# A change to a kernel

A Trainium2 kernel in raw Bass. Each change is traced through the code before it is run; then its result is given, and at the end why.

## The inputs

From the reference program:

~~~python
D_MODEL = 1024
BATCH = 1
SEQ = 128
DEPTH = 2
DEC_BATCH = 1
DEC_SEQ = 512
PAST_LEN = 128
GRID_W = 64
N_EVEN = (DEPTH + 1) // 2
N_ODD = DEPTH // 2
N_MOD = 6
RMS_EPS = 1e-6
ROPE_THETA = 10000.0
NEG_INF = -1e30
Q_BLOCK = 128
CONV_DIM = 512
CONV_W = 3
HEAD_DIM_B = 64
N_HEADS_B = 8
N_KV_B = 2
WINDOW = 128
BAND_BLOCK = 128
EVEN_IN = 3 * CONV_DIM + (N_HEADS_B + 2 * N_KV_B) * HEAD_DIM_B
EVEN_OUT = CONV_DIM + N_HEADS_B * HEAD_DIM_B
N_HEADS_C = 8
Q_LORA = 384
KV_LORA = 256
NOPE_C = 64
ROPE_C = 32
V_DIM_C = 64
MLA_SCALE = (NOPE_C + ROPE_C) ** -0.5
CHUNK = 128
N_GROUPS_D = 4
GROUP_DIM_D = 128
D_D = N_GROUPS_D * GROUP_DIM_D
ODD_IN = Q_LORA + KV_LORA + ROPE_C + 2 * D_D
ODD_OUT = N_HEADS_C * V_DIM_C + D_D
PEER_HEADS = 8
PEER_DK = 256
N_KEYS = 128
N_EXPERTS = N_KEYS * N_KEYS
PEER_TOPK = 16
PEER_BLOCK = 128
kernel_name = "hybrid_diffusion_prefix_step"
~~~

The reference program's inputs, by name, type and shape:

~~~text
x_prompt: float32 [1, 128, 1024]
x_sample: float32 [1, 512, 1024]
cache_attn_k: float32 [1, 1, 128, 2, 64]
cache_attn_v: float32 [1, 1, 128, 2, 64]
cache_mla_ckv: float32 [1, 1, 128, 256]
cache_mla_krope: float32 [1, 1, 128, 32]
c: float32 [1, 1024]
c_ctx: float32 [1024]
w_mod: float32 [2, 1024, 6144]
b_mod: float32 [2, 6144]
g_norm1: float32 [2, 1024]
g_norm2: float32 [2, 1024]
ev_w_in: float32 [1, 1024, 2304]
ev_conv_w: float32 [1, 3, 512]
ev_sink: float32 [1, 8]
ev_w_out: float32 [1, 1024, 1024]
od_w_in: float32 [1, 1024, 1696]
od_g_qnorm: float32 [1, 384]
od_w_uq: float32 [1, 384, 768]
od_g_kvnorm: float32 [1, 256]
od_w_ukv: float32 [1, 256, 1024]
od_g_sgu: float32 [1, 512]
od_w_spatial: float32 [1, 4, 128, 128]
od_b_spatial: float32 [1, 4, 128]
od_w_out: float32 [1, 1024, 1024]
peer_wq: float32 [2, 1024, 2048]
peer_subkeys: float32 [2, 8, 2, 128, 128]
peer_u: float32 [2, 16384, 1024]
peer_v: float32 [2, 16384, 1024]
g_final: float32 [1024]
~~~

## The kernel

This version passes the check below. Parts that the changes do not touch are left out, as marked.

~~~python
import concourse.bass as bass
from concourse import mybir
from contextlib import ExitStack
P = 128
D, KD = 1024, 8
NP_TOK, NL_TOK = 128, 512
T, NT = 640, 5
HALF = 320
NKEY, PICKS = 128, 128
NH = 8
EPS = 1e-6
SCALE_B, SCALE_C = 64.0 ** -0.5, 96.0 ** -0.5
SPLIT, FOUND = 8, 8
GROUP = 4
# ... lines 15 to 17 left out
    def add(layer, kind, n, made=1, size=1024, together=False):
# ... lines 19 to 41 left out
    slot, before, loads, had = [], [], [], {}
# ... lines 43 to 56 left out
def build(nc, a):
    F, R, U32, BF = mybir.dt.float32, mybir.dt.float32r, mybir.dt.uint32, mybir.dt.bfloat16
    ALU, ACT, AX = mybir.AluOpType, mybir.ActivationFunctionType, mybir.AxisListType
    ctx = ExitStack()
    with ctx:
# ... lines 62 to 65 left out
        def at(name, shape, off, dt=F):
            return nc.alloc_sbuf_tensor_at(name, shape, dt, offset=off)
# ... lines 68 to 102 left out
        sink = sb("sink", [P, NH])
# ... lines 104 to 106 left out
        ss = sb("ss", [P, 8])
        c_cols = sb("c_cols", [P, KD, 2])
        tok = sb("tok", [P, 1])
        tokens, asides = sb("tokens", [P, NT - 1]), sb("asides", [P, NT - 1])
        tmp_at = end[0]
        tmp = sb("tmp", [P, 2, T])
        rstd = sb("rstd", [P, T])
        picks = at("picks", [P, 3, NT, PICKS], tmp_at)
        a_out_at = end[0]
        a_out = sb("a_out", [P, 2, T])
        work = end[0]
        room = base + slab_bytes - work
        assert room >= 62464, room
        y = at("y", [P, KD, T], work)
        kT = at("kT", [P, 768], work + 20480)
        vt = at("vt", [P, 6, P], work + 23552)
        u_pad = at("u_pad", [P, 648], work + 26624)
        gate_c = at("gate_c", [P, T], work + 29216)
        conv = at("conv", [P, 642], work + 31776)
        s_sb = at("s_sb", [P, 4, 512], work + 36416)
        pt_sb = at("pt_sb", [P, 2, 512], work + 44608)
        vv = at("vv", [P, NT, 512], work + 20480)
        vt1 = at("vt1", [P, 6, 512], work + 20480)
        cq = at("cq", [P, 3, T], work + 32768)
        ckv = at("ckv", [P, 2, T], work + 40448)
        ckv_old = at("ckv_old", [P, 2, P], work + 45568)
        kr = at("kr", [32, T], work + 46592)
        kr_rope = at("kr_rope", [32, 2, NL_TOK], work + 49152)
        p_sb = at("p_sb", [P, 2, T], work + 46592)
        pt1 = at("pt1", [P, T], work + 51712)
        ws_t = at("ws_t", [P, 4, P], work)
        b_s = at("b_s", [1, 4, P], work + 2048)
        g_sgu = at("g_sgu", [P, 512], work + 4096)
        cq_hi = at("cq_hi", [P, 3, T], act_at, R)
        cq_lo = at("cq_lo", [P, 3, T], act_at + 7680, R)
        ckv_hi = at("ckv_hi", [P, 2, 768], act_at + 15360, R)
        ckv_lo = at("ckv_lo", [P, 2, 768], act_at + 21504, R)
        k_head = at("k_head", [96, 2, 768], act_at + 27648)
        q_head = at("q_head", [96, 2, T], act_at + 33792)
        c_all = at("c_all", [P, 2, D], work + 54272)
        w_mod = at("w_mod", [P, BY_DVE, D], act_at)
        w_mod0 = at("w_mod0", [P, FIRST_MOD - BY_DVE, D], work)
        w_mod_b = at("w_mod_b", [P, 2, D], work + 36416)
        w_mod_d = [at(f"w_mod_d{i}", [P, D], (work + 49152, tmp_at)[i]) for i in range(2)]
        w_mod_c = at("w_mod_c", [P, 3, D], work + 20480)
        w_mod_v = [at(f"w_mod_v{i}", [P, D], act_at + 32768 + 4096 * i) for i in range(2)]
        w_mod_u = at("w_mod_u", [P, 4, D], work + 16384)
        unread_u = at("unread_u", [P, 2, D], work + 32768)
        unread = at("unread", [P, D], a_out_at)
        scores = at("scores", [P, NT, 16, NKEY], work)
        subk = at("subk", [P, 16, NKEY], work + 40960)
        cand = at("cand", [P, NH, 16, 16], work + 40960)
        top_v = at("top_v", [P, 16, 16], work + 49152)
        top_i = at("top_i", [P, 16, 16], work + 50176, U32)
        top_f = at("top_f", [P, 16, 16], work + 51200)
        best = at("best", [P, NH, 16], work + 52224)
        place = at("place", [P, NH, 16], work + 52736, U32)
        part_i = at("part_i", [P, NH, 16], work + 53248, U32)
        part_f = at("part_f", [P, NH, 16], work + 53760)
        gate_v = at("gate_v", [P, NT - 1, PICKS], work + 8192)
        spot_i = at("spot_i", [P, NT - 1, PICKS], work + 10240, U32)
        spot, repeated = at("spot", [P, PICKS], work + 49152), at("repeated", [P, PICKS], work + 49664)
        aside, some = at("aside", [P, PICKS], work + 50176), at("some", [P, PICKS], work + 50688)
        same, same_g = at("same", [P, 16 * 112], work + 40960), at("same_g", [P, 16 * 112], work + 16384)
        zeros = [at(f"zeros{l}", [P, NL_TOK], work + (34368, 54272)[l]) for l in range(2)]
        ag = at("ag", [P, 4, 2, NL_TOK], work)
        p_his = at("p_his", [P, SPLIT, NL_TOK], act_at, R)
        p_los = at("p_los", [P, SPLIT, NL_TOK], act_at + 16384, R)
        found = at("found", [P, FOUND, D], work + 16384)
        total = at("total", [P, D], a_out_at)
        unread_v = at("unread_v", [P, D], tmp_at)
        where = at("where", [P, 2, PICKS], work + 45056)
        where_i = at("where_i", [P, 2, PICKS], rope_at, U32)
        pick_act = at("pick_act", [P, PICKS], rope_at + 1024)
        part_now = at("part_now", [P, 8], rope_at + 1536)
        p_out = [at("p_out0", [P, 512], mask_at), at("p_out1", [P, 512], rope_at + 2048)]
        l_out = [at(f"l_out{i}", [P, NL_TOK], a_out_at + 2048 * i) for i in range(2)]
        gate_d = [nc.dram_tensor(f"gate_d{l}", (SPOTS + NL_TOK * PICKS, 1), F, kind="Internal").ap() for l in range(2)]
        gate_rows = [t[0:SPOTS].rearrange("(c p t) o -> c p (t o)", c=NKEY, p=P) for t in gate_d]
        act_p = [nc.dram_tensor(f"act_p{l}", (NKEY * P * NP_TOK, 1), F, kind="Internal").ap() for l in range(2)]
        act_p_rows = [t.rearrange("(t e) o -> t (e o)", t=NP_TOK) for t in act_p]
        acc = [ctx.enter_context(nc.psum_tensor(f"acc{i}", [P, 2, 512], F)) for i in range(2)]
        aux = [ctx.enter_context(nc.psum_tensor(f"aux{i}", [P, 2, 512], F)) for i in range(2)]
        const_in = sem("const_in")
        const1_in, cache_in, cache1_in = sem("const1_in"), sem("cache_in"), sem("cache1_in")
        raw_in = [sem(f"raw_in{i}") for i in range(SPLIT)]
        hi_done, lo_done, slot_ready = sem("hi_done"), sem("lo_done"), sem("slot_ready")
        made = sem("made")
        taken = [sem(f"taken{i}") for i in range(2)]
        mod_in = [sem(f"mod_in{i}") for i in range(FIRST_MOD)]
        mod_b_in = [sem(f"mod_b_in{i}") for i in range(2)]
        mod_d_in = [sem(f"mod_d_in{i}") for i in range(2)]
        mod_c_in = [sem(f"mod_c_in{i}") for i in range(3)]
        x_in, ones_in, c_cols_in, c_ready = sem("x_in"), sem("ones_in"), sem("c_cols_in"), sem("c_ready")
        mod_pe_used = sem("mod_pe_used")
        mod_used, silu_ready = sem("mod_used"), sem("silu_ready")
        mod_v_in = [sem(f"mod_v_in{i}") for i in range(2)]
        mod_u_in, mod_u_used = [sem(f"mod_u_in{i}") for i in range(4)], sem("mod_u_used")
        mod_v_used, mod_v_sum, c_in = sem("mod_v_used"), sem("mod_v_sum"), sem("c_in")
        dve_step, modulated = sem("dve_step"), sem("modulated")
        sq_ready, sq_used = sem("sq_ready"), sem("sq_used")
        var_ready, rstd_ready = sem("var_ready"), sem("rstd_ready")
        h_ready, hi_ready, lo_ready = sem("h_ready"), sem("hi_ready"), sem("lo_ready")
        rope_done, rope_applied = sem("rope_done"), sem("rope_applied")
        s_done, s_read = sem("s_done"), sem("s_read")
        neg_ready, e_ready, p_ready = sem("neg_ready"), sem("e_ready"), sem("p_ready")
        pt_done, pt_ready, pv_done, pv_read = sem("pt_done"), sem("pt_ready"), sem("pv_done"), sem("pv_read")
        state_out = sem("state_out")
        mix_done, mix_read, vv_ready = sem("mix_done"), sem("mix_read"), sem("vv_ready")
        conv_ready, ss_ready, ss_inv, ss_root = sem("conv_ready"), sem("ss_ready"), sem("ss_inv"), sem("ss_root")
        lat_norm, lat_hi, lat_lo, kr_ready = sem("lat_norm"), sem("lat_hi"), sem("lat_lo"), sem("kr_ready")
        sc_done, sc_read = sem("sc_done"), sem("sc_read")
        subk_in = sem("subk_in")
        shifted, exp_done, picks_ready = sem("shifted"), sem("exp_done"), sem("picks_ready")
        zero_ready, zero_out = sem("zero_ready"), [sem(f"zero_out{l}") for l in range(2)]
        spots_ready, spots_out = sem("spots_ready"), [sem(f"spots_out{t}") for t in range(NT - 1)]
        a_st = [sem(f"a_stored{i}") for i in range(2)]
        ag_in = [sem(f"ag_in{i}") for i in range(4)]
        p_made, p_hi, p_lo = sem("p_made"), sem("p_hi"), sem("p_lo")
        v_done, v_taken, v_sum = sem("v_done"), sem("v_taken"), sem("v_sum")
        hi_v, lo_v, where_ready = sem("hi_v"), sem("lo_v"), sem("where_ready")
        found_in = [sem(f"found_in{i}") for i in range(FOUND)]
        act_in = [sem(f"act_in{i}") for i in range(2)]
        made_p, taken_p = sem("made_p"), sem("taken_p")
        p_st = [sem(f"p_stored{i}") for i in range(2)]
        part_ready, added, total_turned = sem("part_ready"), sem("added"), sem("total_turned")
        y_ready, y_out = sem("y_ready"), sem("y_out")
        block = ctx.enter_context(nc.Block())
        N_CONST, N_CONST1 = 10, 5
        MODS_U = 16
        MODS_AT = 14 * SPLIT
        MODS_LATE = 8
        MODS_B, MODS_D, MODS_C = range(16, 26), range(26, 32), range(32, 40)
# ... lines 240 to 249 stand in the diff
        UM = {l: product_at(l, "u") for l in range(2)}
        IN = {l: product_at(l, "in") for l in range(2)}
        DZV = product_at(1, "dzv")
        UKV, HEAD = product_at(1, "ukv_v"), product_at(1, "head")
        UC = {l: chunk_at(l, "u") for l in range(2)}
        VC = {l: chunk_at(l, "v") for l in range(2)}
        A_ALL = (NKEY // 2, NKEY // 2)
        BODIES = NKEY // SPLIT
        NUNIT = NT * NH
        OCTETS = PICKS // 8
        FOURS = NKEY // GROUP
        V_BANKS = [(b, h) for b in ("aux1", "aux0", "acc0", "acc1") for h in range(2)]
        ADDS = [("latent", k) for k in range(4)] + [("prompt", k) for k in range(4)] + \
               [(side, k) for k in range(4, KD) for side in ("latent", "prompt")]
        SQ = [0, 8, 16, 24, 27, 29, 37]
        CONV_FIRST, CONV_EVERY = 2, 3
        MIXED_AT = [34, 35, 36, 37, 38, 39, 40]
        UNITS0 = [(j, s, b) for j in range(4) for s in range(2) for b in range(NT)]
        def local(b):
            lo, hi = max(1, b - 1), min(4, b + 1)
            return lo + 1, hi - lo + 1
        def key_tiles(b):
            return [1] if b == 0 else [0] + [local(b)[0] + c for c in range(local(b)[1])]
        def s_bank(u):
            return aux[0][:, u % 2, :]
        def conv_done(v):
            c = CONV_FIRST + v // CONV_EVERY
            return c if v >= 0 and v % CONV_EVERY == CONV_EVERY - 1 and c < 12 else None
        def keys_of(b):
            return P if b == 0 else P + local(b)[1] * P
        def halves(t):
            return t.rearrange("p (h t) -> p h t", h=2)
        def wait(eng, s, value):
            if not isinstance(value, int) or value > 0:
                eng.wait_ge(s, value)
        def has_taken(eng, m):
            eng.wait_ge(taken[m % 2], m // 2 + 1)
        def split_by_pool(n):
            return n + 1 - SPLIT_BOTH * CHUNKS[n][0]
        def input_by_both(l, c):
            return SPLIT_BOTH * l + c - LATE + 1
        def value_by_both(l, c):
            return SPLIT_BOTH * l + NKEY - LATE + c + 1
        def last_use(n):
            layer, kind, i, size, first, past = CHUNKS[n]
            if kind == "v":
                return v_done, NKEY * layer + i + 1
            if kind == "u":
                return made_p, NKEY // GROUP * layer + i // GROUP + 1
            return made, past
        def v_bank(dt):
            name, h = V_BANKS[dt]
            return {"aux1": aux[1], "aux0": aux[0], "acc0": acc[0], "acc1": acc[1]}[name][:, h, :]
        def landing(slot, size=1024):
            return w_in[:, slot, 0:size]
        def source(n):
            layer, kind, i, size = CHUNKS[n][:4]
            if kind in ("u", "v"):
                return a[kind][layer, i]
# ... lines 309 to 320 left out
        def _(sp):
            def load_chunk(n):
                if BEFORE[n] is not None:
# ... lines 324 to 333 left out
            for l in range(2):
# ... lines 335 to 359 left out
                def load_inputs(i, u):
                    if isinstance(i, int) and i == 0:
                        sp.wait_ge(*last_use(BEFORE[UC[l] + u]))
                    else:
                        sp.wait_ge(made_p, FOURS * l + u // GROUP - 1 + 2 * i)
# ... lines 365 to 394 left out
                for u in range(GROUP):
# ... lines 396 to 401 left out
                for u in range(GROUP):
                    load_ag(u, u)
                for u in range(GROUP, SPLIT):
# ... lines 405 to 411 left out
                for u in range(GROUP, SPLIT):
# ... lines 413 to 428 left out
        def _(pool):
# ... lines 430 to 438 left out
            def split_loop(l):
                first = UC[l]
                with pool.Fori(0, LATE // SPLIT) as i:
# ... lines 442 to 495 left out
        def _(pe):
# ... lines 497 to 537 left out
            def by_token(m, tiles, width, kt=KD, hi=a_hi, lo=a_lo, weights=None, ready=None):
# ... lines 539 to 542 left out
                if ready is not None:
                    order.sort(key=lambda jk: jk[1])
                for j, k in order:
                    if ready is not None and j == 0:
# ... lines 547 to 673 left out
            def experts(l):
# ... lines 675 to 682 left out
                def prompt_steps(g, first_slot, bank):
                    if l or not (isinstance(g, int) and g < 2):
                        pe.wait_ge(taken_p, FOURS * l + g - 1)
                    w, n = slice(first_slot, first_slot + GROUP), slice(0, P)
# ... lines 687 to 694 left out
                def four_chunks(c, i, far, split, split_value):
                    for j in range(GROUP + 1):
                        if j < GROUP:
# ... lines 698 to 700 left out
                        else:
                            steps = prompt_steps(c // GROUP + far // GROUP * i, c % SPLIT, c // GROUP % 2)
# ... lines 703 to 708 left out
                def early(i):
                    for c in (0, GROUP):
                        four_chunks(c, i, SPLIT, lo_done, by_pool)
                def late(i):
                    for c in (LATE, LATE + GROUP):
# ... lines 714 to 717 left out
                with pe.Fori(1, LATE // SPLIT) as i:
                    early(i)
                with pe.Fori(0, (NKEY - LATE) // SPLIT) as i:
# ... lines 721 to 746 left out
                values(BODIES - 1, past=GROUP)
                for u in range(GROUP, SPLIT):
                    chunk_ready(BODIES - 1, u)
                for dt in range(KD):
                    for u in range(GROUP, SPLIT):
# ... lines 752 to 839 left out
            for v in range(NUNIT):
                h, b = divmod(v, NT)
                if h + 1 < NH:
# ... lines 843 to 867 left out
        def _(act):
# ... lines 869 to 937 left out
            def store_zeros(l, n):
# ... lines 939 to 941 left out
                act.dma_start(gate_rows[l][keys].rearrange("e p t -> p e t"),
                              zeros[l][:].unsqueeze(1).to_broadcast([P, NKEY // ZEROS, NL_TOK]))\
                   .then_inc(zero_out[l], 16)
            for u in range(NUNIT + 4):
# ... lines 946 to 961 left out
                if conv_done(u - 3) is not None:
# ... lines 963 to 972 left out
                    if k == 0:
                        act.wait_ge(made, OUT[0])
                    if k < 4:
                        act.wait_ge(conv_ready, k + 1)
                    act.activation(a_hi[:, k, :], y[:, k, :], ACT.Copy).then_inc(hi_ready, 1)
            def out_and_route(l):
                act.wait_ge(pv_read, NUNIT * (l + 1))
                act.dma_start(subk[:], a["subk"][l]).then_inc(subk_in, 16)
                if l == 0:
                    act.wait_ge(conv_ready, 4)
                else:
                    act.wait_ge(mix_read, NT)
                act.wait_ge(made, OUT[l])
                for k in range(0 if l else KD - 1, KD):
                    act.activation(a_hi[:, k, :], y[:, k, :], ACT.Copy).then_inc(hi_ready, 1)
                if l == 0:
                    act.wait_ge(mod_used, MODS_D.stop - (FIRST_MOD - BY_DVE))
                squares(x, complete=lambda k: has_taken(act, OUT[l] + k))
                root()
                high(2 * l + 1)
                act.wait_ge(lo_ready, KD * (3 + 3 * l))
                for i in range(16):
                    m, n = WQ[l] + i, 16 * l + i
                    if i >= 2:
                        act.wait_ge(sc_done, n - 1)
                    take(m, halves(tmp[:, i % 2, :]), feature(m))
            def experts(l):
                def activation(slot, m0, made_value, stores, taken_value, c):
                    out = l_out[slot]
                    act.wait_ge(made, made_value)
                    wait(act, a_st[slot], 16 * stores)
                    act.activation(out[:], acc[0][:, m0 % 2, :], ACT.Gelu_apprx_tanh).then_inc(taken[m0 % 2], 1)
                    act.wait_ge(taken[m0 % 2], taken_value)
                    act.dma_start(a["act_s"][l, bass.ds(c, 1), :, P:T].rearrange("o p n -> (o p) n"), out[:])\
                       .then_inc(a_st[slot], 16)
                def prompt(g, k):
                    act.wait_ge(made_p, FOURS * l + g + 1)
                    if not (isinstance(g, int) and g < 2 and l == 0):
                        act.wait_ge(p_st[k], 16 * (FOURS // 2) * l + 8 * (g - k))
                    act.activation(p_out[k][:], acc[1][:, k, :], ACT.Gelu_apprx_tanh).then_inc(taken_p, 1)
                    act.wait_ge(taken_p, FOURS * l + g + 1)
                    act.dma_start(act_p_rows[l][:, bass.ds(4 * P * g, 4 * P)], p_out[k][:]).then_inc(p_st[k], 16)
                def high_u(c, i):
                    act.wait_ge(raw_in[c % SPLIT], 16 * LOADS[UC[l] + c % SPLIT] + 16 * (c // SPLIT) + 16 * i)
                    act.activation(w_hi[:, c % SPLIT, :], landing(c % SPLIT), ACT.Copy).then_inc(hi_v, 1)
                def group(g, i, splits):
                    for j in range(GROUP):
                        c = GROUP * g + j
                        m0 = UM[l] + c
                        activation(c % 2, m0, m0 + 1 + SPLIT * i, A_ALL[c % 2] * l + c // 2 + 4 * i,
                                   m0 // 2 + 1 + 4 * i, SPLIT * i + c)
                        if splits:
                            for k in ((), (0,), (1,), (2, 3))[j]:
                                high_u(GROUP * (g + 1) + k, i)
                    prompt(g + 2 * i, g % 2)
                def exponentials(n):
                    act.wait_ge(shifted, NT * l + n + 1)
                    gate_in = picks[:, 2, ROUTED[n], :]
                    act.activation(gate_in, gate_in, ACT.Exp).then_inc(exp_done, 1)
                def bodies(first, past):
# ... lines 1033 to 1043 stand in the diff
                group(30, 0, True)
                def high_v(i, u):
                    slot = u
                    act.wait_ge(raw_in[slot], 16 * LOADS[VC[l] + u] + 16 * i)
                    act.activation(w_hi[:, slot, :], landing(slot), ACT.Copy).then_inc(hi_v, 1)
                def high_p(i, u):
                    n = NKEY * l + u + SPLIT * i
                    act.wait_ge(p_made, n + 1)
                    if isinstance(i, int) and i == 0:
                        act.wait_ge(made_p, FOURS * (l + 1))
                    else:
                        act.wait_ge(v_done, n - SPLIT + 1)
                    act.activation(p_his[:, u, :], ag[:, u % 4, 0, :], ACT.Copy).then_inc(p_hi, 1)
                for c in range(NKEY - GROUP, NKEY):
                    m0 = UM[l] + c
                    activation(c % 2, m0, m0 + 1, A_ALL[c % 2] * l + c // 2, m0 // 2 + 1, c)
                    if c in (NKEY - 3, NKEY - 2):
                        for u in range(2):
                            high_v(0, 2 * (c - NKEY + 3) + u)
                high_p(0, 0)
                prompt(FOURS - 1, 1)
                high_p(0, 1)
                for u in range(2, SPLIT):
                    if u >= 4:
                        high_v(0, u)
                    high_p(0, u)
                with act.Fori(1, BODIES) as i:
                    for u in range(SPLIT):
                        high_p(i, u)
                        high_v(i, u)
            out_and_route(0)
            experts(0)
            def x_complete(l):
                return lambda k: act.wait_ge(v_taken, 16 * l + ADDS.index(("prompt", k)) + 1)
            squares(x, complete=x_complete(0))
            for dst, name in ((perm, "perm1"), (rope, "rope1"), (ws_t, "ws_t"), (b_s, "b_s"), (g_sgu, "g_sgu")):
                act.dma_start(dst[:], a[name]).then_inc(const1_in, 16)
            root()
            for n in range(4):
                store_zeros(1, n)
            high(2)
            for i in range(3):
                m, n = DZV + i, min(2, NT - 2 * i)
                take(m, vv[:, 2 * i:2 * i + n, :], acc[m % 2][:, 0:n, :], ACT.Gelu_apprx_tanh)
            for i in (1, 2):
                has_taken(act, DZV + i)
            act.wait_ge(lo_ready, KD * 4)
            for t in range(NT):
                if t:
                    act.wait_ge(ss_ready, t)
                act.activation(rstd[:, 0:512], vv[:, t, :], ACT.Square, accum_out=ss[:, t:t + 1])\
                   .then_inc(ss_ready, 1)
            for c in range(3):
                m = IN[1] + c
                take(m, halves(cq[:, c, :]), feature(m))
            act.wait_ge(ss_inv, 1)
            act.activation(ss[:, 0:NT], ss[:, 0:NT], ACT.Sqrt).then_inc(ss_root, 1)
            for c in range(2):
                m = IN[1] + 3 + c
                take(m, halves(ckv[:, c, :]), feature(m))
# ... lines 1104 to 1148 left out
            for u in range(NUNIT + 2):
                if u >= 2:
# ... lines 1151 to 1154 left out
                    if h + 1 < NH and b in (0, 2):
# ... lines 1156 to 1176 left out
        def _(dve):
            steps = [0]
            def note(ins):
                ins.then_inc(dve_step, 1)
                steps[0] += 1
            def settle():
                dve.wait_ge(dve_step, steps[0])
            def step(ins):
                note(ins)
                settle()
# ... lines 1187 to 1205 left out
            def add_to_x(k, l, row, banks, free):
                parts = [(slice(0, P), banks[0][:, 0:P], 0), (slice(P, HALF), banks[0][:, P:HALF], 1),
                         (slice(HALF, T), banks[1][:, 0:HALF], 1)]
                for i, (cols, src, c) in enumerate(parts):
                    ins = dve.scalar_tensor_tensor(x[:, k, cols], src, mod[:, l, KD * row + k, c:c + 1],
                                                   x[:, k, cols], ALU.mult, ALU.add)
                    if i < 2:
                        note(ins)
                ins.then_inc(free, 1)
            def rotate(i, src, bank, cos_sin, mult_rows=P):
                t = rstd[0:mult_rows, 0:NL_TOK]
                dve.wait_ge(rope_done, i + 1)
                note(dve.tensor_tensor(t, bank, cos_sin[:, 1, :], ALU.mult))
# ... lines 1219 to 1229 left out
            def add_bias(l, first=0, past=48):
                step(dve.tensor_tensor(mod[:, l, first:past], mod[:, l, first:past],
                                       b_mod[:, l, first:past].unsqueeze(2).to_broadcast([P, past - first, 2]),
# ... lines 1233 to 1245 left out
            def gains(n):
                row = (1, 4)[n % 2]
                step(dve.scalar_tensor_tensor(gain[:, n], mod[:, n // 2, KD * row:KD * row + KD, :], 1.0,
                                              g_norm[:, n, :].unsqueeze(2).to_broadcast([P, KD, 2]),
# ... lines 1250 to 1268 left out
            def conv_in(j):
# ... lines 1270 to 1275 left out
                note(dve.tensor_tensor(u_pad[:, 1:129], bank[:, 0, 0:P], gate_c[:, 0:P], ALU.mult))
                note(dve.tensor_tensor(u_pad[:, 131:323], bank[:, 0, P:HALF], gate_c[:, P:HALF], ALU.mult))
# ... lines 1278 to 1285 left out
            def conv_out(j):
                has_taken(dve, IN[0] + 6 + 3 * j)
                note(dve.tensor_tensor(y[:, j, 0:P], y[:, j, 0:P], conv[:, 0:P], ALU.mult))
# ... lines 1289 to 1293 left out
            for u in range(NUNIT + 3):
# ... lines 1295 to 1304 left out
                if u < NUNIT:
# ... lines 1306 to 1311 left out
                    if b > 0:
                        note(ins)
                        skip = P * (local(b)[0] - b)
                        ins = dve.scalar_tensor_tensor(s_sb[:, u % 4, P:n], s_bank(u)[:, P:n], SCALE_B,
                                                       mask[:, skip:skip + n - P], ALU.mult, ALU.add)
                    ins.then_inc(s_read, 1)
                    dve.wait_ge(s_read, u + 1)
                    step(dve.reduce_max(st[:, 0:1], s_sb[:, u % 4, 0:n], AX.X))
                    dve.tensor_scalar(st[:, 1:2], st[:, 0:1], sink[:, hd:hd + 1], -1.0, ALU.max, ALU.mult)\
                       .then_inc(neg_ready, 1)
                for after, piece in enumerate((conv_in, conv_sum, conv_out)):
                    c = conv_done(u - 4 - after)
                    if c is not None and c % 3 == 2:
                        piece(c // 3)
                if u in D_AT:
                    i = D_AT.index(u)
                    modulate_next(MODS_D[i], w_mod_d[i % 2][:], mod_d_in[i % 2], i // 2 + 1)
            def out_and_route(l):
                s = 1 + 3 * l
                for k in range(0 if l else KD - 1, KD):
                    low_part(k, s)
                def modulate_c(i):
                    modulate_next(MODS_C[i], w_mod_c[:, i % 3, :], mod_c_in[i % 3], i // 3 + 1)
                if l == 0:
                    add_bias(0, FIRST_MOD, MODS_C.start)
                    modulate_c(0)
                    modulate_c(1)
                for k in range(KD):
                    m = OUT[l] + k
                    dve.wait_ge(made, m + 1)
                    add_to_x(k, l, 2, (acc[m % 2][:, 0, :], acc[m % 2][:, 1, :]), taken[m % 2])
                    if l == 0 and k + 2 < len(MODS_C):
                        modulate_c(k + 2)
                if l == 0:
                    add_bias(0, MODS_C.start, MODS_C.stop)
                gains(2 * l + 1)
                variance()
                normed(s + 1)
                if l == 0:
                    dve.wait_ge(zero_out[0], 16 * ZEROS)
                for i in range(16):
                    n = 16 * l + i
                    dve.wait_ge(sc_done, n + 1)
                    note(dve.tensor_copy(scores[:, 0:4, i, :],
                                         aux[n % 2][:, 0, :].rearrange("p (t k) -> p t k", t=4)))
                    dve.tensor_copy(scores[:, 4, i, :], aux[n % 2][:, 1, 0:P]).then_inc(sc_read, 1)
                dve.wait_ge(sc_read, 16 * (l + 1))
            def top16(heads, values, indices, data, spend):
                for half in range(2):
                    r = slice(8 * half, 8 * half + 8)
                    for h in range(heads):
                        note(dve.max(values[:, h, r], data(h)))
                    settle()
                    spend()
                    for h in range(heads):
                        note(dve.max_index(indices[:, h, r], values[:, h, r], data(h)))
                    settle()
                    spend()
                    if half == 0:
                        for h in range(heads):
                            note(dve.match_replace(data(h), values[:, h, r], data(h), NEG))
                        settle()
                        spend()
            def low_u(l, c):
                dve.wait_ge(hi_v, input_by_both(l, c))
                dve.tensor_tensor(w_lo[:, c % SPLIT, :], landing(c % SPLIT), w_hi[:, c % SPLIT, :].bitcast(F),
# ... lines 1378 to 1384 stand in the diff
                        lows[0] += 1
                def spend(us):
                    if spent[0] is not None:
# ... lines 1388 to 1394 stand in the diff
                    top16(16, top_v, top_i, data, lambda: spend(3.9))
                    step(dve.tensor_copy(top_f[:], top_i[:]))
                    side = [v[:].rearrange("p (h s) k -> p h s k", s=2) for v in (top_v, top_f)]
                    step(dve.tensor_tensor(cand[:], side[0][:, :, 0, :].unsqueeze(3).to_broadcast(four),
                                           side[0][:, :, 1, :].unsqueeze(2).to_broadcast(four), ALU.add))
                    spend(2.5)
                    top16(NH, best, place, lambda h: cand[:, h].rearrange("p i j -> p (i j)"), lambda: spend(3.1))
                    for s, (amount, op) in enumerate(((4, ALU.logical_shift_right), (15, ALU.bitwise_and))):
                        step(dve.tensor_scalar(part_i[:], place[:], amount, None, op))
                        step(dve.tensor_copy(part_f[:], part_i[:]))
                        step(dve.tensor_tensor(cand[:], part_f[:].unsqueeze(3).to_broadcast(four),
                                               iota[:, 0:16].unsqueeze(1).unsqueeze(1).to_broadcast(four),
                                               ALU.is_equal))
                        spend(3.1)
                        step(dve.tensor_tensor(cand[:], cand[:],
                                               side[1][:, :, s, :].unsqueeze(2).to_broadcast(four), ALU.mult))
                        step(dve.tensor_reduce(picks[:, s, t, :].rearrange("p (h k) -> p h k", h=NH), cand[:],
                                               AX.X, ALU.add))
                        spend(4.6)
                    gate = picks[:, 2, t, :].rearrange("p (h k) -> p h k", h=NH)
# ... lines 1415 to 1420 stand in the diff
                    dve.wait_ge(exp_done, NT * l + ROUTED.index(t) + 1)
                    every = picks[:, 2, t, :].rearrange("p (h k) -> p h k", h=NH)
                    sums = best[:, :, 0]
                    step(dve.tensor_reduce(sums, every, AX.X, ALU.add))
                    step(dve.reciprocal(sums, sums))
                    step(dve.tensor_tensor(every, every, sums.unsqueeze(2).to_broadcast([P, NH, 16]), ALU.mult))
                def place_gates(t):
                    share(t)
                    expert, gate, total = some[:], picks[:, 2, t, :], gate_v[:, t - 1, :]
                    note(dve.tensor_copy(total, gate))
                    note(dve.memset(repeated[:], 0.0))
                    step(dve.scalar_tensor_tensor(expert, picks[:, 1, t, :], float(P), picks[:, 0, t, :],
# ... lines 1433 to 1438 stand in the diff
                        eq_g = same_g[:, 0:16 * n].rearrange("p (k j) -> p k j", k=16)
                        step(dve.tensor_tensor(eq, expert[:, k].unsqueeze(2).to_broadcast(pairs),
                                               expert[:, 0:n].unsqueeze(1).to_broadcast(pairs), ALU.is_equal))
                        spend(cost)
                        note(dve.tensor_tensor(eq_g, eq, gate[:, 0:n].unsqueeze(1).to_broadcast(pairs), ALU.mult))
                        step(dve.tensor_reduce(spot[:, 0:n], eq.rearrange("p k j -> p j k"), AX.X, ALU.max))
                        spend(2 * cost)
                        note(dve.tensor_tensor(repeated[:, 0:n], repeated[:, 0:n], spot[:, 0:n], ALU.max))
                        step(dve.tensor_reduce(aside[:, 0:16], eq_g, AX.X, ALU.add))
                        step(dve.tensor_tensor(total[:, k], total[:, k], aside[:, 0:16], ALU.add))
                        spend(cost + 0.4)
                    note(dve.tensor_scalar(spot[:], expert, float(NL_TOK), tokens[:, t - 1:t], ALU.mult, ALU.add))
                    step(dve.tensor_scalar(aside[:], iota[:], asides[:, t - 1:t], None, ALU.add))
                    step(dve.tensor_tensor(aside[:], aside[:], spot[:], ALU.subtract))
                    step(dve.tensor_tensor(aside[:], aside[:], repeated[:], ALU.mult))
                    step(dve.tensor_tensor(spot[:], spot[:], aside[:], ALU.add))
                    dve.tensor_copy(spot_i[:, t - 1, :], spot[:]).then_inc(spots_ready, 1)
# ... lines 1456 to 1466 stand in the diff
                place_gates(4)
                share(0)
                def modulate_u(t):
                    row = mod[:, 0, 40 + t] if t < MODS_LATE else mod[:, 1, t - MODS_LATE]
                    dve.wait_ge(mod_u_in[t % 4], 16 * (t // 4 + 1))
                    wait(dve, mod_u_used, t)
                    for c in range(2):
                        ins = dve.tensor_tensor_reduce(out=unread_u[:, c, :], in0=w_mod_u[:, t % 4, :],
                                                       in1=c_all[:, c, :], scale=1.0, scalar=0.0, op0=ALU.mult,
                                                       op1=ALU.add, accum_out=row[:, c:c + 1])
                    ins.then_inc(mod_u_used, 1)
                for c in range(lows[0], NKEY):
                    if l == 0 and c >= MODS_AT:
                        modulate_u(c - MODS_AT)
                    low_u(l, c)
                if l == 0:
                    for t in range(NKEY - MODS_AT, MODS_LATE + MODS_U):
                        modulate_u(t)
                    dve.wait_ge(mod_u_used, MODS_LATE + MODS_U)
                    add_bias(0, 40, 48)
                step(dve.scalar_tensor_tensor(where[:, 0, :], picks[:, 1, 0, :], float(P), picks[:, 0, 0, :],
                                              ALU.mult, ALU.add))
                step(dve.tensor_scalar(where[:, 1, :], where[:, 0, :], tok[:, 0:1], None, ALU.add))
                if l:
                    step(dve.tensor_scalar(where[:, 0, :], where[:, 0, :], float(NKEY * P), None, ALU.add))
                dve.tensor_copy(where_i[:], where[:]).then_inc(where_ready, 1)
            def experts(l):
                def form(i, k):
                    n = NKEY * l + k + SPLIT * i
                    dve.wait_ge(ag_in[k % 4], 32 * (32 * l + k // 4 + 1) + 64 * i)
                    dve.tensor_tensor(ag[:, k % 4, 0, :], ag[:, k % 4, 0, :], ag[:, k % 4, 1, :], ALU.mult)\
                       .then_inc(p_made, 1)
                def low_p(i, k):
                    n = NKEY * l + k + SPLIT * i
                    dve.wait_ge(p_hi, n + 1)
                    dve.tensor_tensor(p_los[:, k, :], ag[:, k % 4, 0, :], p_his[:, k, :].bitcast(F), ALU.subtract)\
                       .then_inc(p_lo, 1)
                def modulate_v(i, s):
                    dve.wait_ge(mod_v_in[s], 16 + 16 * i)
                    for c in range(2):
                        wait(dve, mod_v_sum, 2 * s + c + 4 * i)
                        dve.tensor_tensor_reduce(out=unread_v[:], in0=w_mod_v[s][:], in1=c_all[:, c, :], scale=1.0,
                                                 scalar=0.0, op0=ALU.mult, op1=ALU.add,
                                                 accum_out=mod_v[:, s, c:c + 1]).then_inc(mod_v_sum, 1)
                    dve.wait_ge(mod_v_sum, 2 * s + 2 + 4 * i)
                    dve.tensor_copy(mod[:, 1, bass.ds(MODS_U + s + 2 * i, 1), :], mod_v[:, s:s + 1, :])\
                       .then_inc(mod_v_used, 1)
                def low_v(i, u):
                    slot = u
                    dve.wait_ge(hi_v, value_by_both(l, u) + SPLIT * i)
                    dve.tensor_tensor(w_lo[:, slot, :], landing(slot), w_hi[:, slot, :].bitcast(F),
                                      ALU.subtract).then_inc(lo_v, 1)
                def parts(q, half):
                    dve.wait_ge(act_in[half], 64 * (OCTETS * l + 1) + 64 * q)
                    cols = slice(4 * half, 4 * half + 4)
                    dve.tensor_tensor(part_now[:, cols], pick_act[:, bass.ds(8 * q + 4 * half, 4)],
                                      picks[:, 2, 0, bass.ds(8 * q + 4 * half, 4)], ALU.mult)\
                       .then_inc(part_ready, 1)
                    dve.wait_ge(part_ready, 2 * OCTETS * l + half + 1 + 2 * q)
                def add_row(q, half, j, first=False):
# ... lines 1527 to 1536 left out
                def chunk(i, u, q=None, half=0, first=False):
# ... lines 1538 to 1540 left out
                    if q is not None:
# ... lines 1542 to 1604 left out
            for n in range(NT):
# ... lines 1606 to 1614 left out
                for src, cols in parts:
                    ins = dve.tensor_tensor(lo[:, k, cols], src, hi[:, k, cols].bitcast(F), ALU.subtract)
                    if cols.stop < parts[-1][1].stop:
                        note(ins)
# ... lines 1619 to 1621 left out
            for i in range(2):
                note(dve.tensor_copy(k_head[64:96, i, 0:P], kr[:, 0:P]))
                ins = dve.tensor_copy(k_head[64:96, i, 2 * P:768], kr[:, P:T])
                if i == 0:
                    note(ins)
# ... lines 1627 to 1631 left out
            for u in range(NUNIT + 2):
                if u >= 2:
# ... lines 1634 to 1640 left out
                    if h + 1 < NH and b == 1:
                        turn_head(h + 1)
                if u < NUNIT:
                    n, st = (P if u % NT == 0 else T), stat[:, u % 2, :]
                    dve.wait_ge(s_done, NUNIT + u + 1)
                    step(dve.reduce_max(st[:, 0:1], flat0[u % 2][:, 0:n], AX.X))
# ... lines 1647 to 1683 left out
def layout(i):
# ... lines 1685 to 1701 left out
    o["sink"] = np.broadcast_to(i["ev_sink"][0], (P, NH))
# ... lines 1703 to 1716 left out
    q = uq.reshape(3, P, NH, 96).transpose(2, 1, 0, 3).reshape(NH, P, 288)
    kv = ukv.reshape(2, P, NH, P).transpose(2, 1, 0, 3).reshape(NH, P, 256)
    o["head"] = np.concatenate([q, kv], axis=2)
    o["ukv_v"] = ukv.reshape(2, P, NH, 2, 64)[:, :, :, 1].transpose(1, 0, 2, 3).reshape(P, 1024)
# ... lines 1721 to 1741 left out
    data = layout({n: _np.asarray(v) for n, v in inputs.items()})
# ... lines 1743 to 1759 left out
~~~

## The check

Each version is built for the chip and then run in the instruction-level simulator with its race detector on. The run must end, and the outputs must be finite and agree with the reference within bounds. A version can fail by a data race, a semaphore race, a deadlock, NaN or inf, wrong values, a read of memory that it has not written, or a refusal by the build. The simulator fills memory that was never written with NaN and refuses most reads of bytes that still belong to an earlier tile.

## Change 1, to the kernel above

~~~diff
--- before.py
+++ after.py
@@ -240,10 +240,10 @@
         B_BESIDE, D_BESIDE = range(1, 6), (8, 9, 11, 12, 14, 16)
         C_BESIDE = {25: (0, 5), 26: (5, 6), 27: (6, 7), 28: (7, 8)}
         D_AT = (4, 10, 12, 19, 21, 28)
-        LATE = 24
+        LATE = 16
         SPLIT_BOTH = NKEY - LATE + NKEY
         ROUTED = (1, 2, 3, 4, 0)
-        EXP_AT = (12, 24, 40, 56, 72)
+        EXP_AT = (8, 24, 48, 64, 80)
         ZEROS = 16
         OUT = {l: product_at(l, "out") for l in range(2)}
         WQ = {l: product_at(l, "wq") for l in range(2)}
@@ -1033,11 +1033,11 @@
                     with act.Fori(0, past - first) as i:
                         for g in (2 * first, 2 * first + 1):
                             group(g, i, True)
-                for g in range(3):
+                for g in range(EXP_AT[0] // GROUP):
                     group(g, 0, False)
                 exponentials(0)
-                for g in range(3, 6):
-                    group(g, 0, g == 5)
+                for g in range(EXP_AT[0] // GROUP, EXP_AT[1] // GROUP):
+                    group(g, 0, g + 1 >= LATE // GROUP)
                 for n in range(1, NT):
                     exponentials(n)
                     bodies(EXP_AT[n] // SPLIT, EXP_AT[n + 1] // SPLIT if n < NT - 1 else BODIES - 1)
@@ -1378,7 +1378,7 @@
                                   ALU.subtract).then_inc(lo_v, 1)
             def route(l):
                 four = [P, NH, 16, 16]
-                lows, spent = [LATE], [None]
+                lows, spent, routed = [LATE], [None], [0]
                 def lows_to(past):
                     while lows[0] < past:
                         low_u(l, lows[0])
@@ -1388,7 +1388,8 @@
                         spent[0] += us
                         while spent[0] > 5.3:
                             spent[0] -= 5.3
-                            lows_to(min(lows[0] + 1, NKEY))
+                            with_high = EXP_AT[routed[0]] + GROUP if routed[0] < NT else NKEY
+                            lows_to(min(lows[0] + 1, with_high))
                 def route_tile(t):
                     def data(h):
                         return scores[:, t, h, :]
@@ -1415,6 +1416,7 @@
                     dve.tensor_tensor(gate, best[:], best[:, :, 0:1].to_broadcast([P, NH, 16]),
                                       ALU.subtract).then_inc(shifted, 1)
                     dve.wait_ge(shifted, NT * l + ROUTED.index(t) + 1)
+                    routed[0] += 1
                     spend(0.3)
                 def share(t):
                     lows_to(EXP_AT[ROUTED.index(t)])
@@ -1433,6 +1435,8 @@
                                                   ALU.mult, ALU.add))
                     spend(1.5)
                     for h in range(1, NH):
+                        if spent[0] is None and h == NH - 1:
+                            spent[0] = 0.0
                         n = 16 * h
                         k, pairs, cost = slice(n, n + 16), [P, 16, n], 0.28 * h + 0.2
                         eq = same[:, 0:16 * n].rearrange("p (k j) -> p k j", k=16)
@@ -1456,11 +1460,10 @@
                     dve.wait_ge(spots_ready, (NT - 1) * l + t)
                     spend(1.5)
                 route_tile(1)
+                place_gates(1)
                 route_tile(2)
-                place_gates(1)
-                spent[0] = 0.0
+                place_gates(2)
                 route_tile(3)
-                place_gates(2)
                 route_tile(4)
                 place_gates(3)
                 route_tile(0)
~~~

### Trace

1. Hunks in order.
   - Constants: `LATE` 24→16 and `EXP_AT` (12,24,40,56,72)→(8,24,48,64,80). These touch `SPLIT_BOTH`, the trips of the pool and PE loops, and the thresholds on `hi_v` and `lo_v`.
   - ACT `experts`: the group counts before `exponentials(0)`, and which groups call `high_u` (`w_hi`, `raw_in`, `hi_v`).
   - `route`: a counter `routed`.
   - `spend`: the cap for `lows_to` becomes `with_high`.
   - `route_tile`: `routed[0] += 1` after `shifted`.
   - `place_gates`: `spent[0] = 0.0` moves into the pair loop at h = 7 of the first call.
   - Order of calls: `place_gates(1)` now precedes `route_tile(2)`, and `place_gates(2)` precedes `route_tile(3)`. Buffers: `scores`, `same`, `same_g`, `spot`, `aside`, `some`, `repeated`, `best`, `cand`, `gate_v`, `spot_i`.

2. Constants. `SPLIT_BOTH` = 128−16+128 = 240. `input_by_both(0,16)` = 1, `input_by_both(0,127)` = 112, and `value_by_both(0,0)` = 113. For layer 1 these shift by 240. The pool runs `Fori(0, 2)`, chunks 0..15. PE runs `Fori(1, 2)` for `early` and `Fori(0, 14)` for `late`, from c = 16 and 20; `c % SPLIT` is 0 and 4, and `c // GROUP % 2` is 0 and 1, as for 24 and 28. 16 is a multiple of 8, so slots and banks line up. The bodies of these loops are partly left out.

3. ACT groups. Groups 0 and 1 run without splits, then `exponentials(0)`, then groups 2..5 with `g + 1 >= 4`: g = 3 splits 16..19, g = 4 splits 20..23, g = 5 splits 24..27. Then `bodies(3, 6)` covers groups 6..11 and splits 28..51; `bodies(6, 8)`, `bodies(8, 10)` and `bodies(10, 15)` follow, and `group(30, 0, True)` splits 124..127. Every chunk 16..127 is split once and in order, so the `hi_v` counts agree with step 2.

4. Does the DVE wait for a `high_u` that ACT cannot reach? ACT reaches `exponentials(n)` after groups below `EXP_AT[n]`, with splits up to `EXP_AT[n] + 3`. While `routed[0]` is n, the cap is `EXP_AT[n] + GROUP`:
   - n = 0: cap 12, but `lows[0]` is 16, so `lows_to(12)` does nothing.
   - n = 1: cap 28, and 27 is split before `exponentials(1)`.
   - n = 2: cap 52, and 51 is split in group 11.
   - n = 5: cap 128.

   The cap `with_high` closes this side.

5. The other direction: ACT needs PE results for chunks below `EXP_AT[n]`, which need their lows. `share(t)` first runs `lows_to(EXP_AT[ROUTED.index(t)])` and only then waits on `exp_done`. For t = 1 that is 8, all by the pool; for t = 2 it is 24; for t = 3 it is 48. The last trip, t = 0, gives 80. For low 48, `high_u(48)` follows the activation of chunk 45, whose low was issued earlier on the DVE. No cycle shows in these lines.

6. `shifted` and `exp_done`. `route_tile(1)` raises `shifted` to 1; ACT's `exponentials(0)` waits 1 and works on `ROUTED[0]` = 1. `share(1)` waits `exp_done` ≥ 1. With `route_tile(2)` not yet run, that wait is met by the first increment alone. `spots_ready` is still raised in the order t = 1, 2, 3, 4. These counts hold.

7. Now the reordered calls and memory. `scores = at("scores", [P, NT, 16, NKEY], work)`: one token tile is 16·128·4 = 8192 bytes per partition. Tile 0 is work+0..8192, tile 1 is 8192..16384, tile 2 is 16384..24576, tile 3 is 24576..32768, and tile 4 is 32768..40960. All five are filled in `out_and_route` by `scores[:, 0:4, i, :]` and `scores[:, 4, i, :]`, before any routing.

8. What does `place_gates(1)` write?
   - `gate_v` at 8192..10240 and `spot_i` at 10240..12288: within tile 1, which `route_tile(1)` has finished reading.
   - `same` at 40960..48128: the space of `cand`, past tile 4.
   - `spot`, `repeated`, `aside`, `some` at 49152..51200: over `top_v` and `top_i`, rewritten by the next `route_tile`.
   - `same_g` at work+16384, 16·112·4 = 7168 bytes: 16384..23552.

   Does `same_g` meet live scores? It is the first 7168 of the 8192 bytes of tile 2: whole rows h = 0..13 of its 16.

9. Order in the old code: `route_tile(1)`, `route_tile(2)`, then `place_gates(1)`, so tile 2 was dead by then. In the new code `place_gates(1)` comes directly after `route_tile(1)`. For h = 1, n = 16, and `note(dve.tensor_tensor(eq_g, eq, gate..., ALU.mult))` writes 256 floats, rows 0 and 1 of tile 2. A middle trip, h = 4, n = 64, writes 1024 floats, rows 0..7. The last, h = 7, n = 112, writes 1792 floats, rows 0..13. Nothing printed restores them.

10. Then `route_tile(2)` takes `data(h)` as `scores[:, 2, h, :]` and `top16(16, top_v, top_i, data, ...)` searches it. For h = 0..13 it finds products of equality flags and gates of tile 1, mostly zeros, instead of key scores. Only rows 14 and 15 are genuine. So the picked experts and gates of tile 2, latent tokens 128..255, are wrong for at least seven of eight heads. This recurs in each layer and on every schedule.

11. Could the fault surface as something else first? The write and the later reads are all on the DVE. The `note` before the reduce is followed by a `step`, and `settle` waits `dve_step`, so the clobber is ordered and no race arises. The bytes have been written, so no NaN fill is read, and `at` places fixed-address aliases, not pool tiles. The values are finite: 0, gates, or `NEG` after `match_replace`. The indices come from 128 columns and stay in range, so the spots stay in range, and the sum of exponentials includes exp(0) = 1 per head, so `reciprocal` is finite.

12. The second reorder: `place_gates(2)` before `route_tile(3)`. It writes the same `same_g`, 16384..23552, tile 2 only, and tile 3 begins at 24576. `gate_v[:, 1]` and `spot_i[:, 1]` lie in tile 1's space. This one is harmless. `best`, used as `sums` in `share`, is rewritten by the next `route_tile`.

13. Weighing. The split boundary, the ACT schedule and the new cap are consistent as far as the printed lines show. The certain fault is that `same_g` overlays the scores of tile 2 before `route_tile(2)` reads them. The run is expected to end with finite outputs, with the latent tokens of tile 2 routed to wrong experts and so disagreeing with the reference.

Verdict before the run: it gives wrong values (chance of passing: 4 in 100).

### Result

The version read memory that it had not written, or went out of bounds.

~~~text
RuntimeError: Attempt to read data for sbuf tensor scores_118 (id: 76) accessed memory that's potentially conflicting with
  - same_g_135 (line 67, 
~~~

## Trying a fix

Steps 8 to 10 already found this fault: the message, cut after "line 67,", reports a read of `scores_118` conflicting with `same_g_135`, whose bytes lie in tile 2. Multiplying inside `same`, after its max reduction, removes that scratch and keeps the new call order.

~~~diff
--- before.py
+++ after.py
@@ -168,5 +168,5 @@
         spot, repeated = at("spot", [P, PICKS], work + 49152), at("repeated", [P, PICKS], work + 49664)
         aside, some = at("aside", [P, PICKS], work + 50176), at("some", [P, PICKS], work + 50688)
-        same, same_g = at("same", [P, 16 * 112], work + 40960), at("same_g", [P, 16 * 112], work + 16384)
+        same = at("same", [P, 16 * 112], work + 40960)
         zeros = [at(f"zeros{l}", [P, NL_TOK], work + (34368, 54272)[l]) for l in range(2)]
         ag = at("ag", [P, 4, 2, NL_TOK], work)
@@ -1441,13 +1441,12 @@
                         k, pairs, cost = slice(n, n + 16), [P, 16, n], 0.28 * h + 0.2
                         eq = same[:, 0:16 * n].rearrange("p (k j) -> p k j", k=16)
-                        eq_g = same_g[:, 0:16 * n].rearrange("p (k j) -> p k j", k=16)
                         step(dve.tensor_tensor(eq, expert[:, k].unsqueeze(2).to_broadcast(pairs),
                                                expert[:, 0:n].unsqueeze(1).to_broadcast(pairs), ALU.is_equal))
                         spend(cost)
-                        note(dve.tensor_tensor(eq_g, eq, gate[:, 0:n].unsqueeze(1).to_broadcast(pairs), ALU.mult))
                         step(dve.tensor_reduce(spot[:, 0:n], eq.rearrange("p k j -> p j k"), AX.X, ALU.max))
+                        step(dve.tensor_tensor(eq, eq, gate[:, 0:n].unsqueeze(1).to_broadcast(pairs), ALU.mult))
                         spend(2 * cost)
                         note(dve.tensor_tensor(repeated[:, 0:n], repeated[:, 0:n], spot[:, 0:n], ALU.max))
-                        step(dve.tensor_reduce(aside[:, 0:16], eq_g, AX.X, ALU.add))
+                        step(dve.tensor_reduce(aside[:, 0:16], eq, AX.X, ALU.add))
                         step(dve.tensor_tensor(total[:, k], total[:, k], aside[:, 0:16], ALU.add))
                         spend(cost + 0.4)
~~~

The equality flags are reduced into `spot` and settled before the multiply overwrites them, and the multiply settles before `aside` is summed, so values and ordering hold. `same` ends at 48128, past tile 4. The number of `dve_step` increments is unchanged. The remaining risk is a left-out load gated on `spots_ready` that assumed the old call order, or a left-out use of `same_g`; both seem unlikely beside the consistent split counts. Chance of passing: 88 in 100.

The patched version passed the check.

The run confirms that the in-place multiply removes the conflict in the new call order and that no further fault shows in this check; the patched version was not run on a chip. It cures the fault and keeps the whole change. The cost is one added ordering: the multiply, which was only noted ahead of the max reduce, now waits for that reduce and settles itself.

## Why change 1 failed

The rule that decides comes from the check: most reads of the bytes of one named tensor as that tensor are refused after another has been written over them, until they are written anew. Before the change only the order of calls protected these lines: `route_tile(2)` ran before `place_gates(1)`, so tile 2 was already spent when the scratch was written.

A chip would be harmed too: by the code's addresses and order, routing would search gate products instead of scores (not run).

The trace in hindsight. Steps 7 to 10 reach the cause, and their byte counts hold. Step 11 went wrong: "`at` places fixed-address aliases, not pool tiles", so the read was taken to go through and only yield finite wrong numbers. It was assumed, without checking, that the simulator's ownership test covers pool tiles alone. The check as printed says that the simulator "refuses most reads of bytes that still belong to an earlier tile", and the run applied that test to two tensors placed by `at`. The refusal comes before any output is compared. Step 13 carried the slip into the forecast of a run that ends with finite, wrong outputs: the run stops with an error at the read.

Step 10's account of wrong picks describes what would follow without the refusal (not run). The trace named no second fault, and the patched version passed without showing one.

To carry over. When a change reorders stages that share bytes through `at` offsets, compare each moved write's byte range with every named tensor whose bytes are still to be read before they are written anew; in this simulator most such reads stop the run, before any wrong value reaches an output.
